# A change to a kernel

A Trainium2 kernel in raw Bass. Each change is traced through the code before it is run; then its result is given, and at the end why.

## The inputs

From the reference program:

~~~python
D_MODEL = 1024
BATCH = 1
SEQ = 256
DEPTH = 1
DEC_BATCH = 8
DEC_SEQ = 1
PAST_LEN = 2048
PAGE_SIZE = 128
N_BRANCH = 4
BR_WIDTH = D_MODEL // 2
N_GROUPS = 4
GROUP_CH = BR_WIDTH // N_GROUPS
CHUNK = 128
CONV_B_WIDTH = 3
POOL_WINDOWS = (2, 4, 8, 16)
POOL_STATE = max(POOL_WINDOWS) - 1
CONF_WIDTH = 31
N_EXPERTS = 64
TOP_K = 8
N_EXPERT_GROUPS = 8
TOPK_GROUPS = 4
D_EXPERT = D_MODEL // 4
D_SHARED = D_EXPERT
ROUTED_SCALE = 2.5
EPS = 1e-6
A_COLS = 2 * BR_WIDTH
B_COLS = 3 * BR_WIDTH
C_COLS = BR_WIDTH
D_COLS = 2 * BR_WIDTH
G_COLS = N_BRANCH * D_MODEL
IN_COLS = A_COLS + B_COLS + C_COLS + D_COLS + G_COLS
IN_SPLITS = (A_COLS, A_COLS + B_COLS, A_COLS + B_COLS + C_COLS, A_COLS + B_COLS + C_COLS + D_COLS)
kernel_name = "hybrid_gated_conv_pool_chunkmlp_moe_decoder_step"
~~~

The reference program's inputs, by name, type and shape:

~~~text
x_prompt: float32 [1, 256, 1024]
x_sample: float32 [8, 1, 1024]
state_conv: float32 [1, 8, 2, 512]
state_pool: float32 [1, 8, 15, 512]
state_conf: float32 [1, 8, 30, 512]
c_prompt: float32 [1, 1024]
c_sample: float32 [8, 1024]
ada_w: float32 [1, 1024, 6144]
ada_b: float32 [1, 6144]
norm1_g: float32 [1, 1024]
norm2_g: float32 [1, 1024]
w_in: float32 [1, 1024, 8192]
sgu_ln_g: float32 [1, 512]
sgu_ln_b: float32 [1, 512]
sgu_w: float32 [1, 4, 128, 128]
sgu_b: float32 [1, 4, 128]
conv_w: float32 [1, 3, 512]
pool_w: float32 [1, 4, 128, 128]
pool_scale: float32 [1, 512]
conf_w: float32 [1, 31, 512]
conf_b: float32 [1, 512]
conf_ln_g: float32 [1, 512]
conf_ln_b: float32 [1, 512]
w_branch: float32 [1, 4, 512, 1024]
w_out: float32 [1, 1024, 1024]
router_w: float32 [1, 1024, 64]
router_bias: float32 [1, 64]
e_gate: float32 [1, 64, 1024, 256]
e_up: float32 [1, 64, 1024, 256]
e_down: float32 [1, 64, 256, 1024]
s_gate: float32 [1, 1024, 256]
s_up: float32 [1, 1024, 256]
s_down: float32 [1, 256, 1024]
final_g: float32 [1024]
~~~

## The kernel

This version passes the check below. Parts that the changes do not touch are left out, as marked.

~~~python
from contextlib import ExitStack
import numpy as np
import concourse.bass as bass
from concourse import mybir
F32 = mybir.dt.float32
F32R = mybir.dt.float32r
I32 = mybir.dt.int32
ALU = mybir.AluOpType
ACT = mybir.ActivationFunctionType
AX = mybir.AxisListType
P = 128
D = 1024
KT = D // P
# ... lines 14 to 16 left out
NS = 8
TOK = SEQ + NS
TILES = [(0, P), (P, P), (2 * P, NS)]
NC_ROWS = NS + 1
HC, HP, HF = 2, 15, 30
NE = 64
NG = 8
TOPG = 4
FE = D // 4
EPS = 1e-6
ROUTED_SCALE = 2.5
BLK = 512
UNIT = BLK // 2
RING = 4
NBANK = 8
# ... lines 32 to 102 left out
        return "z", j, 2 * h + q
    return "zg", (j - 8) // 2, 4 * (j % 2) + 2 * h + q
BIG = 4096.0
CAP = P
# ... lines 107 to 112 stand in the diff
                      conv_w, pool_w, pool_scale, conf_w, conf_b, conf_ln_g, conf_ln_b,
                      w_branch, w_out, router_w, router_bias, e_gate, e_up, e_down,
                      s_gate, s_up, s_down, final_g,
                      y_prompt, y_sample, conv_p, pool_p, conf_p, conv_s, pool_s, conf_s, chunk_v_s,
                      h_table, y_even, y_odd):
    with ExitStack() as ctx:
        def sb(name, shape, dt=F32):
            return ctx.enter_context(nc.sbuf_tensor(name, shape, dt))
        twins = {}
        def sb_twin(name, shape):
            t = sb(name, shape)
            at = nc.sbuf_base - 4 * int(np.prod(shape[1:]))
            twins[name] = nc.alloc_sbuf_tensor_at(name + "_r", shape, F32R, offset=at)
            return t
        def as_r(ap):
            return bass.AP(tensor=twins[ap.tensor.name], offset=ap.offset, ap=ap.ap)
        def sem(name):
            return ctx.enter_context(nc.semaphore(name))
        psum = ctx.enter_context(nc.psum_tensor("psum", [P, NBANK, 512], F32))
# ... lines 132 to 151 left out
        confH = take(CT * NS * HF).rearrange("p (c s h) -> p c s h", c=CT, h=HF)
        x_sb = sb("x_sb", [P, 3, D])
        xn = sb_twin("xn", [P, 3, D])
        hT = sb_twin("hT", [P, KT, TOK])
# ... lines 156 to 162 stand in the diff
        sgub = mid[:, 3616:4128].rearrange("p (g q) -> p g q", g=CT)
# ... lines 164 to 171 stand in the diff
        rtb = sb("rtb", [P, NE])
        cT = sb("cT", [P, KT, NC_ROWS])
        prm = sb("prm", [P, CT, NPROW])
        S1 = sb("S1", [P, KT, NC_ROWS])
# ... lines 176 to 209 left out
        hTf = hT[:, :, :].rearrange("p k t -> p (k t)")
# ... lines 211 to 213 left out
        st_conf, st_conv, st_pool = st_rows[:, 0, :], st_rows[:, 1, :], bc[:, 1, 0:BR]
        y_rows = mT[:, :, :].rearrange("p k t -> p (k t)")[:, 0:2 * D].rearrange("p (b d) -> p b d", b=2)
        xg = [xn[:, 0, :], xn[:, 1, :], xn[:, 2, :], bc[:, 2, :]]
# ... lines 217 to 219 left out
        stat = xnf[:, 0:2 * TOK].rearrange("p (a t) -> p a t", a=2)
        hT_hi = xnf[:, 784:784 + KT * TOK].rearrange("p (k t) -> p k t", k=KT)
        y_hi = early[:, AT_CGP:AT_CGP + CT * TOK].rearrange("p (c t) -> p c t", c=CT)
        m_hi = sg
# ... lines 224 to 248 stand in the diff
        scattered = [sem(f"scattered{b}") for b in range(2)]
        gu_full = [sem(f"gu_full{s}") for s in range(UNROLL)]
        down_full = [sem(f"down_full{s}") for s in range(UNROLL)]
        def col(c, r, n=P):
            return prm[0:n, c, r:r + 1]
        def await_full(eng, name):
            b, before = bank_of(name)
            eng.wait_ge(bank_full[b], before + 1)
            return psum[:, b, :]
        def free(ins, name):
            return ins.then_inc(bank_free[bank_of(name)[0]], 1)
        def await_freed(eng, name):
            b, before = bank_of(name)
            eng.wait_ge(bank_free[b], before + 1)
        def need(eng, sem_, value):
            if not isinstance(value, int) or value > 0:
                eng.wait_ge(sem_, value)
# ... lines 266 to 282 left out
            n = KT * UNIT // 2
            return high_room(u)[:, q * n:(q + 1) * n].rearrange("p (k n) -> p k n", k=CT if u[0] == "br" else KT)
        def await_unit(eng, u):
            i = UNIT_AT[u]
# ... lines 287 to 292 stand in the diff
        fin_y = wexp[:, 0:1, :].rearrange("p s n -> p (s n)").rearrange("p (t a d) -> p t a d", t=3, a=2)
        def extra_passes(eng, step):
            eng.wait_ge(S["cnt_ready"], 1)
            longest = eng.value_load(cnt_i[0:1, 0:1], min_val=0, max_val=TOK)
            with eng.If(longest > CAP):
                for r in range(1, ROUNDS):
                    with eng.Fori(0, NE) as e:
                        step(r, e, NE * (r - 1) + e)
        block = ctx.enter_context(nc.Block())
        @block.sync
        def _(sp):
            for i, u in enumerate(UNITS):
                if i >= RING:
                    await_full(sp, last_job(UNITS[i - RING], 1))
                sp.dma_start(unit_view(u), unit_source(*u)).then_inc(ring_full[i % RING], 16)
                if u == ("ada", 5, 1):
                    await_full(sp, "modT")
                    sp.dma_start(mod[:, :], ada_b[0:1, 2 * D:].to_broadcast([NC_ROWS, 4 * D])).then_inc(S["ld_mod2"], 16)
            sp.wait_ge(S["consts"], 2)
            for table in (y_even, y_odd):
                for t0, p, a in ((0, P, 2), (SEQ, NS, 1)):
                    sp.dma_start(table[t0:t0 + p * a].rearrange("(p a) (b c) -> p (a b) c", p=p, c=P),
                                 zeros[0:p, :].unsqueeze(1).to_broadcast([p, a * KT, P])).then_inc(S["tables_zero"], 16)
            await_full(sp, ("mix", MIX_ORDER[-1], 1))
            sp.dma_start(wexp[:, 1, 0:2048], s_gate[0].rearrange("(p k) f -> p (k f)", k=KT)).then_inc(S["sh_load"], 16)
            sp.dma_start(wexp[:, 1, 2048:4096], s_up[0].rearrange("(p k) f -> p (k f)", k=KT)).then_inc(S["sh_load"], 16)
            sp.dma_start(wexp[:, 1, 4096:6144], s_down[0].rearrange("(p j) n -> p (j n)", j=2)).then_inc(S["sh_load"], 16)
            def load_expert(e, s):
                sp.dma_start(wexp[:, s, 0:2048], gate_v[e]).then_inc(gu_full[s], 16)
                sp.dma_start(wexp[:, s, 2048:4096], up_v[e]).then_inc(gu_full[s], 16)
                sp.dma_start(wexp[:, s, 4096:6144], down_v[e]).then_inc(down_full[s], 16)
            load_expert(0, 0)
            load_expert(2, 2)
            load_expert(3, 3)
            await_full(sp, ("sy", 2, 1))
# ... lines 328 to 334 stand in the diff
                        sp.dma_start(wexp[:, s, base:base + n], view[bass.ds(UNROLL * i + s, 1)].rearrange("e p n -> (e p) n")).then_inc(f, 16)
            def extra(r, e, n):
# ... lines 337 to 343 stand in the diff
                for a, table in enumerate((y_even, y_odd)):
                    sp.dma_start(fin_y[0:n, t, a], table[t0:t0 + n]).then_inc(fin_ld[t], 16)
            for t, (t0, n) in enumerate(TILES):
                sp.wait_ge(S["fin_ready"], t + 1)
                dst = y_sample[:, 0, :] if t == 2 else y_prompt[0, t0:t0 + n, :]
                sp.dma_start(dst, x_sb[0:n, t, :]).then_inc(S["out_done"], 16)
            sp.wait_ge(S["out_done"], 3 * 16)
        @block.gpsimd
        def _(pool):
            n_chain = [0]
            def link(ins):
                n_chain[0] += 1
                ins.then_inc(S["pool_chain"], 1)
                pool.wait_ge(S["pool_chain"], n_chain[0])
# ... lines 358 to 367 left out
            g.affine_select(out=ident[:], in_=ident[:], compare_op=ALU.not_equal, fill=1.0, base=0,
                            pattern=[[-1, P]], channel_multiplier=1).then_inc(S["consts"], 1)
# ... lines 370 to 385 left out
            g.memset(sc[:], 0.0).then_inc(S["consts"], 1)
# ... lines 387 to 393 left out
            for c, u in enumerate(SPLIT):
                for q in range(2):
                    pool.wait_ge(S["w_hi"], 2 * c + q + 1)
                    g.tensor_tensor(out=as_r(low(u, q)), in0=low(u, q), in1=as_r(high(u, q)).bitcast(F32),
                                    op=ALU.subtract).then_inc(S["w_lo"], 1)
            for m, t in enumerate(MIX_ORDER):
                t0, n = TILES[t]
                pool.wait_ge(S["h2_ready"], m + 1)
                g.dma_start(h_table[t0:t0 + n], xn[0:n, t, :]).then_inc(S["h2_stored"], 16)
            pool.wait_ge(S["x2_ready"], 6)
            g.dma_start(fing, final_g.rearrange("(a d) -> a d", a=1).to_broadcast([P, D])).then_inc(S["ld_fin"], 16)
            pool.wait_ge(S["h2_stored"], 3 * 16)
            pool.wait_ge(S["tables_zero"], 4 * 16)
# ... lines 407 to 416 left out
            def scatter(i, j):
                e = UNROLL * i + j
                pool.wait_ge(S["scatter_row_ready"], e + 1)
                need(pool, scattered[j % 2], 16 * (2 * i + j // 2))
                pool.wait_ge(S["ys_act"], e + 1)
                pool.wait_ge(S["ys_dve"], e + 1)
                pool.sem_inc(S["dma_may_go"], 1)
# ... lines 424 to 435 stand in the diff
            body(0, first=True)
# ... lines 437 to 442 stand in the diff
            def extra(r, e, n):
                pool.wait_ge(S["x_idx"], n + 1)
                pool.sem_inc(S["dma_may_go"], 1)
                g.indirect_dma_start(out=xg[0], out_offset=None, in_=h_table,
                                     in_offset=bass.IndirectOffsetOnAxis(ap=idx[:, 0, 0:1].bitcast(mybir.dt.uint32), axis=0),
                                     bounds_check=last_token, oob_is_err=False).then_inc(S["x_gat"], 16)
                pool.wait_ge(S["x_y"], n + 1)
                pool.sem_inc(S["dma_may_go"], 1)
                g.indirect_dma_start(out=y_even, out_offset=bass.IndirectOffsetOnAxis(ap=idx[:, 0, 0:1].bitcast(mybir.dt.uint32), axis=0),
                                     in_=y_rows[:, 0, :], in_offset=None,
                                     bounds_check=last_token, oob_is_err=False, compute_op=ALU.add).then_inc(S["x_sc"], 16)
                pool.wait_ge(S["x_sc"], 16 * n + 16)
            extra_passes(pool, extra)
            pool.sem_inc(S["moe_done"], 1)
            for t in (1, 2):
                n = TILES[t][1]
                pool.wait_ge(fin_ld[t], 2 * 16)
                g.tensor_tensor(out=fin_y[0:n, t, 0], in0=fin_y[0:n, t, 0], in1=fin_y[0:n, t, 1], op=ALU.add).then_inc(S["fin_sum"], 1)
            pool.wait_ge(S["states_done"], 3 * 16)
            pool.wait_ge(S["v_stored"], 16)
            pool.wait_ge(S["st_stored"], 6 * 16)
        @block.tensor
        def _(pe):
            mm = nc.tensor.matmul
# ... lines 467 to 479 left out
            def mm3(out, a, b, start, stop):
                for x, y in ((0, 0), (0, 1), (1, 0)):
                    last = mm(out, a[x], b[y], start=start and x == y == 0, stop=stop and x == 1)
                return last
# ... lines 484 to 608 left out
            def turn_h(t):
                t0, n = TILES[t]
# ... lines 611 to 616 left out
            for m, t in enumerate(MIX_ORDER):
                t0, n = TILES[t]
# ... lines 619 to 636 left out
            pe.wait_ge(S["sh_load"], 48)
# ... lines 638 to 643 left out
            pe.wait_ge(S["sel_ready"], 1)
# ... lines 645 to 652 left out
            def token_list(i, j):
                e = UNROLL * i + j
                pe.wait_ge(S["oh_ready"], e + 1)
# ... lines 656 to 660 left out
                last.then_inc(S["list_done"], 1)
            claim("lists")
            token_list(0, 0)
            await_freed(pe, ("shared_up", 1))
            for m, (t, h) in enumerate([(t, h) for t in range(3) for h in range(2)]):
                t0, n = TILES[t]
                out = claim(("sy", t, h))
                for f in range(2):
                    last = mm(out[0:n, :], sh_actT[:, f, t0:t0 + n], w_dn[1][:, f, h * BLK:(h + 1) * BLK], start=(f == 0), stop=(f == 1))
                full(last, ("sy", t, h))
                if m < UNROLL - 1:
                    token_list(0, m + 1)
            for name in JOBS[-6:] + ["slot"]:
                await_freed(pe, name)
# ... lines 675 to 696 stand in the diff
                need(pe, S["actT_ready"], e)
                for h in range(2):
                    last = turn(psum[:, 2, h * P:(h + 1) * P], act[:, j % 2, h:FE:2], P)
                last.then_inc(S["tact_done"], 1)
# ... lines 701 to 722 stand in the diff
                        down(pi, pj)
                    if not last:
                        token_list(i + 1, j)
            turn_rows(0, 0)
            body(0, first=True)
            with pe.Fori(1, NE // UNROLL - 1) as i:
                body(i)
            body(NE // UNROLL - 1, last=True)
            turn_act(NE // UNROLL - 1, UNROLL - 1)
            down(NE // UNROLL - 1, UNROLL - 1)
            def extra(r, e, n):
                pe.wait_ge(S["x_oh"], n + 1)
                for t in range(3):
                    rhs = tab[:, t, :, :].rearrange("p e c -> p (e c)")[:, bass.ds(2 * e, 2)]
                    last = mm(psum[:, LIST_BANK, 0:2], oh[:, 0, t, :], rhs, start=(t == 0), stop=(t == 2))
                last.then_inc(S["x_list"], 1)
                pe.wait_ge(S["x_gat"], 16 * n + 16)
                for k in range(KT):
                    last = turn(psum[:, 5 + k // 4, (k % 4) * P:(k % 4 + 1) * P], xg[0][:, k:D:KT], P)
                last.then_inc(S["x_xt"], 1)
# ... lines 743 to 749 stand in the diff
                    last = turn(psum[:, 2, h * P:(h + 1) * P], act[:, 0, h:FE:2], P)
                last.then_inc(S["x_tact"], 1)
# ... lines 752 to 758 stand in the diff
        def _(ac):
            n_chain = [0]
            def link(ins):
                n_chain[0] += 1
                ins.then_inc(S["act_chain"], 1)
                ac.wait_ge(S["act_chain"], n_chain[0])
            def load(dst, src, name):
                ac.dma_start(dst, src).then_inc(S[name], 16)
            F = nc.scalar.activation
# ... lines 768 to 791 left out
            ac.wait_ge(S["ld_c"], 32)
            F(crow[:, :], crow[:, :], ACT.Silu).then_inc(S["c_silu"], 1)
            def row_norm(src_sem, value, done):
# ... lines 795 to 798 left out
                F(st[:, :, 1], st[:, :, 0], ACT.Sqrt, scale=1.0 / D, bias=epsc[:, 0:1]).then_inc(done, 1)
            ac.wait_ge(S["consts"], 2)
# ... lines 801 to 870 left out
            def split_y(n, k):
# ... lines 872 to 879 left out
                F(as_r(y_hi), ybr[:, k], ACT.Copy).then_inc(S["y_hi_ready"], 1)
            for n, k in enumerate(BR_ORDER):
                if k == 0:
                    await_freed(ac, "cmean")
                    F(tmpT[:, :, :], dcv[:, :, :], ACT.Square).then_inc(S["sq_ready"], 1)
                if k == 3:
                    b = await_full(ac, "cvar")
                    free(F(stat[:, 0, :], b[:, 0:TOK], ACT.Sqrt, bias=epsc[:, 0:1]), "cvar")
                    ac.wait_ge(S["dn_ready"], 1)
                    for c in range(CT):
                        F(ybr[:, 3, c, :], dcv[:, c, :], ACT.Silu, scale=col(c, R_CLNG), bias=col(c, R_CLNB)).then_inc(S["yd_ready"], 1)
                split_y(n, k)
                for d in range(KT):
                    while_pe_on("win", 8 + 2 * k + d // 4, d // 2 % 2, d % 2)
                    b = await_full(ac, ("zg", k, d))
                    if n:
                        await_freed(ac, ("pr", BR_ORDER[n - 1], d))
# ... lines 897 to 900 left out
            for half in range(2):
                for d in range(4 * half, 4 * half + 4):
                    ac.wait_ge(S["mrg_ready"], d + 1)
                    F(as_r(m_hi[:, d, :]), mT[:, d, :], ACT.Copy).then_inc(S["m_hi_ready"], 1)
                split_until(2 * SPLIT_AT["out", 1, half] + 2)
            def h2_out(t):
                t0, n = TILES[t]
                for h in range(2):
                    b = await_full(ac, ("h2T", t, h))
                    free(F(hT[:, 4 * h:4 * h + 4, t0:t0 + n], b[:, 0:4 * n].rearrange("p (k c) -> p k c", k=4), ACT.Copy), ("h2T", t, h))
            for m, t in enumerate(MIX_ORDER):
                t0, n = TILES[t]
                ac.wait_ge(S["x2_ready"], 2 * m + 2)
                link(F(xn[0:n, t, :], x_sb[0:n, t, :], ACT.Square, accum_out=st[0:n, t, 0:1]))
                F(st[0:n, t, 1:2], st[0:n, t, 0:1], ACT.Sqrt, scale=1.0 / D, bias=epsc[0:n, 0:1]).then_inc(S["x2_sq"], 1)
# ... lines 916 to 918 left out
            b = await_full(ac, "logit")
            for t, (t0, n) in enumerate(TILES):
                last = F(sc[0:n, t, :], b[0:n, t * NE:(t + 1) * NE], ACT.Sigmoid)
            free(last, "logit")
# ... lines 923 to 973 stand in the diff
                link(F(xn[0:n, t, :], x_sb[0:n, t, :], ACT.Square, accum_out=st[0:n, t, 0:1]))
                F(st[0:n, t, 1:2], st[0:n, t, 0:1], ACT.Sqrt, scale=1.0 / D, bias=epsc[0:n, 0:1]).then_inc(S["fin_sq"], 1)
        @block.vector
        def _(ve):
            n_chain = [0]
            V = nc.vector
            def mark(ins):
                n_chain[0] += 1
                ins.then_inc(S["dve_chain"], 1)
                return n_chain[0]
            def link(ins):
                ve.wait_ge(S["dve_chain"], mark(ins))
            ve.wait_ge(S["consts"], 2)
# ... lines 987 to 992 left out
            ve.wait_ge(S["x_sq"], 1)
            link(V.reciprocal(st[:, :, 2], st[:, :, 1]))
            for t, (t0, n) in enumerate(TILES):
                V.tensor_scalar(xn[0:n, t, :], x_sb[0:n, t, :], st[0:n, t, 2:3], None, ALU.mult).then_inc(S["x_norm"], 1)
            b = await_full(ve, "cT")
            free(V.tensor_copy(cT[:].rearrange("p k r -> p (k r)"), b[:, 0:KT * NC_ROWS]), "cT")
            b = await_full(ve, "prow0")
            free(V.tensor_copy(prm[:].rearrange("p c r -> p (c r)"), b[:, 0:CT * NPROW]), "prow0")
            b = await_full(ve, "wsT")
            free(V.tensor_copy(wsT.rearrange("p g q -> p (g q)"), b[:, :]), "wsT")
            ve.wait_ge(S["ld_param"], NPARAM * 16)
            for c in range(CT):
                last = V.tensor_scalar(wdiag[:, c, :], ident[0:NS, 0:NS], w00[:, c:c + 1], None, ALU.mult)
            last.then_inc(S["ws_ready"], 1)
            for n, (dst, rows) in enumerate(((convH.rearrange("p c s h -> p c (s h)"), NS * HC),
# ... lines 1008 to 1010 left out
                b = await_full(ve, ("hist", n))
                free(V.tensor_copy(dst, b[:, 0:CT * rows].rearrange("p (c r) -> p c r", c=CT)), ("hist", n))
            def ada_out(j):
                for h in range(2):
                    b = await_full(ve, ("ada", j, h))
# ... lines 1016 to 1033 left out
                V.tensor_tensor(hT[:, k, SEQ:TOK], hT[:, k, SEQ:TOK], S1[:, k, 0:NS], ALU.add).then_inc(S["h_ready"], 1)
            for k in range(KT):
                ve.wait_ge(S["h_hi"], k + 1)
                V.tensor_tensor(as_r(hT[:, k, :]), hT[:, k, :], as_r(hT_hi[:, k, :]).bitcast(F32), ALU.subtract).then_inc(S["h_split"], 1)
# ... lines 1038 to 1091 left out
                V.scalar_tensor_tensor(ybr[:, 2, c, SEQ:], part, 1.0 / win, new, ALU.mult, ALU.subtract).then_inc(S["pooled_ready"], 1)
# ... lines 1093 to 1102 left out
                V.tensor_tensor(ybr[:, 0, c, :], ybr[:, 0, c, :], tmpT[:, c, :], ALU.mult).then_inc(S["ya_ready"], 1)
# ... lines 1104 to 1122 left out
                    V.scalar_tensor_tensor(mod[:, 2 * D:3 * D], mod[:, 2 * D:3 * D], 1.0, bc[0:NC_ROWS, 2, :], ALU.add, ALU.mult).then_inc(S["g2_rows"], 1)
# ... lines 1124 to 1131 left out
            for n, k in enumerate(BR_ORDER):
# ... lines 1133 to 1139 left out
                    V.tensor_tensor(dcv[:, :, :], dcv[:, :, :], stat[:, 1:2, :].to_broadcast([P, CT, TOK]), ALU.mult).then_inc(S["dn_ready"], 1)
                ve.wait_ge(S["y_hi_ready"], n + 1)
                V.tensor_tensor(as_r(ybr[:, k]), ybr[:, k], as_r(y_hi).bitcast(F32), ALU.subtract).then_inc(S["y_split"], 1)
                for d in range(KT):
# ... lines 1144 to 1147 left out
                    else:
                        free(V.tensor_tensor(sg[:, d, :], b[:, 0:TOK], sg[:, d, :], ALU.mult), ("pr", k, d))
                        await_freed(ve, ("pr", k, d))
                        ins = V.tensor_tensor(mT[:, d, :], mT[:, d, :], sg[:, d, :], ALU.add)
# ... lines 1152 to 1159 left out
                V.tensor_tensor(as_r(mT[:, d, :]), mT[:, d, :], as_r(m_hi[:, d, :]).bitcast(F32), ALU.subtract).then_inc(S["m_split"], 1)
            def rows_of(i, t, n, a, b):
                return mod[0:n, i * D + a:i * D + b] if t == 2 else bc[0:n, i, a:b]
            await_freed(ve, ("bc", 0, 1))
            await_freed(ve, ("bc", 2, 1))
            for m, t in enumerate(MIX_ORDER):
                t0, n = TILES[t]
# ... lines 1167 to 1205 left out
            V.tensor_tensor(sel[:], sel[:], valid[:].unsqueeze(2).to_broadcast([P, 3, NE]), ALU.mult).then_inc(S["sel_ready"], 1)
            ve.wait_ge(S["sel_ready"], 1)
# ... lines 1208 to 1213 left out
            b = await_full(ve, "slot")
# ... lines 1215 to 1217 left out
            await_freed(ve, "slot")
            V.tensor_copy(cnt_i[:], cnt_f[:]).then_inc(S["cnt_ready"], 1)
            def one_hot(i, j):
# ... lines 1221 to 1225 left out
                last.then_inc(S["oh_ready"], 1)
            def list_out(i, j):
                e = UNROLL * i + j
                ve.wait_ge(S["list_done"], e + 1)
                need(ve, S["scatter_row_ready"], e - 3)
                need(ve, S["act_ready"], e - 3)
                V.tensor_scalar(idx[:, j, :], psum[:, LIST_BANK, 0:1], BIG, None, ALU.add)
                V.tensor_copy(gcol[:, j, :], psum[:, LIST_BANK, 1:2]).then_inc(S["lst_ready"], 1)
            def keep_scatter_row(i, j):
                e = UNROLL * i + j
# ... lines 1236 to 1246 stand in the diff
                need(ve, S["tact_done"], e - 1)
                V.scalar_tensor_tensor(act[:, j % 2, :], psum[:, j % 2, FE:2 * FE], gcol[:, j, :], silu[:, j % 2, :],
# ... lines 1249 to 1292 stand in the diff
                    last = V.tensor_scalar(oh[:, 0, t, :], iota_f[:], posm[:, t, bass.ds(e, 1)], float(-CAP * r), ALU.subtract, ALU.is_equal)
                last.then_inc(S["x_oh"], 1)
                ve.wait_ge(S["x_list"], n + 1)
# ... lines 1296 to 1302 stand in the diff
                V.tensor_copy(y_rows[:, 0, :].rearrange("p (b n) -> p b n", b=2), psum[:, 3:5, :]).then_inc(S["x_y"], 1)
                ve.wait_ge(S["x_sc"], 16 * n + 16)
            extra_passes(ve, extra)
            for t, (t0, n) in enumerate(TILES):
                if t == 0:
                    ve.wait_ge(fin_ld[t], 2 * 16)
                    link(V.tensor_tensor(fin_y[0:n, t, 0], fin_y[0:n, t, 0], fin_y[0:n, t, 1], ALU.add))
                else:
                    ve.wait_ge(S["fin_sum"], t)
                link(V.tensor_tensor(fin_y[0:n, t, 0], fin_y[0:n, t, 0], rows_of(3, t, n, 0, D), ALU.mult))
                V.tensor_tensor(x_sb[0:n, t, :], x_sb[0:n, t, :], fin_y[0:n, t, 0], ALU.add).then_inc(S["fin_red"], 1)
            ve.wait_ge(S["ld_fin"], 16)
            for t, (t0, n) in enumerate(TILES):
                ve.wait_ge(S["fin_sq"], t + 1)
                link(V.reciprocal(st[0:n, t, 2:3], st[0:n, t, 1:2]))
                V.scalar_tensor_tensor(x_sb[0:n, t, :], x_sb[0:n, t, :], st[0:n, t, 2:3], fing[0:n, :], ALU.mult, ALU.mult).then_inc(S["fin_ready"], 1)
# ... lines 1319 to 1342 left out
~~~

## The check

Each version is built for the chip and then run in the instruction-level simulator with its race detector on. The run must end, and the outputs must be finite and agree with the reference within bounds. A version can fail by a data race, a semaphore race, a deadlock, NaN or inf, wrong values, a read of memory that it has not written, or a refusal by the build. The simulator fills memory that was never written with NaN and refuses most reads of bytes that still belong to an earlier tile.

## Change 1, to the kernel above

~~~diff
--- before.py
+++ after.py
@@ -107,6 +107,7 @@
 ROUNDS = -(-TOK // CAP)
 UNROLL = 4
 NPARAM = 8
+PIECE = 2 * 2 * FE
 SLOTF = 2 * KT * FE + 2 * D
 def bass_decoder_step(nc, x_prompt, x_sample, state_conv, state_pool, state_conf, c_prompt, c_sample,
                       ada_w, ada_b, norm1_g, norm2_g, w_in, sgu_ln_g, sgu_ln_b, sgu_w, sgu_b,
@@ -156,7 +157,7 @@
         mod = sb("mod", [NC_ROWS, 4 * D])
         bc = sb("bc", [P, 4, D])
         mT = sb_twin("mT", [P, KT, TOK])
-        mid = sb("mid", [P, 5 * D + 64])
+        mid = sb_twin("mid", [P, 5 * D + 64])
         dcv = mid[:, 0:CT * TOK].rearrange("p (c t) -> p c t", c=CT)
         v_sb = mid[:, 1056:2592].rearrange("p (t c) -> p t c", t=3)
         lnv = mid[:, 2592:3616].rearrange("p (a c) -> p a c", a=2)
@@ -164,8 +165,9 @@
         poolw = mid[:, 4128:4640].rearrange("p (g q) -> p g q", g=CT)
         wsT = mid[:, 4640:5152].rearrange("p (g q) -> p g q", g=CT)
         crow = mid[0:NC_ROWS, 0:D]
-        shared = mid[:, 0:3 * D].rearrange("p (t d) -> p t d", t=3)
-        xgT = mid[:, 3 * D:5 * D].rearrange("p (b k c) -> p b k c", b=2, k=KT)
+        piece_rooms = [mid[:, n * PIECE:(n + 1) * PIECE] for n in range(3)]
+        xgT_hi = mid[:, 3 * D:4 * D].rearrange("p (k c) -> p k c", k=KT)
+        xgT_lo = mid[:, 4 * D:5 * D].rearrange("p (k c) -> p k c", k=KT)
         w00 = sb("w00", [NS, CT])
         wdiag = sb("wdiag", [NS, CT, NS])
         rtw = sb("rtw", [P, KT, NE])
@@ -224,25 +226,27 @@
         spare_hi = [early[:, AT_GLUP:AT_GLUP + KT * UNIT], early[:, AT_YBR1:AT_YBR1 + KT * UNIT]]
         silu = hTf[:, 0:512].rearrange("p (b f) -> p b f", b=2)
         act = hTf[:, 512:1024].rearrange("p (b f) -> p b f", b=2)
-        actT = hTf[:, 1024:1536].rearrange("p (b j c) -> p b j c", b=2, j=2)
+        actT_hi = hTf[:, 1024:1536].rearrange("p (b j c) -> p b j c", b=2, j=2)
+        actT_lo = hTf[:, 1536:2048].rearrange("p (b j c) -> p b j c", b=2, j=2)
         mTf = mT[:, :, :].rearrange("p k t -> p (k t)")
         sh_silu = mTf[:, 0:2 * TOK].rearrange("p (j t) -> p j t", j=2)
         sh_actT = mTf[:, 2 * TOK:4 * TOK].rearrange("p (j t) -> p j t", j=2)
+        sh_part = mTf[:, 1056:1056 + BLK]
         fing = bc[:, 0, :]
         oh = bc[:, 1, 0:6 * P].rearrange("p (b t c) -> p b t c", b=2, t=3)
         bank_full = [sem(f"bank_full{b}") for b in range(NBANK)]
         bank_free = [sem(f"bank_free{b}") for b in range(NBANK)]
         ring_full = [sem(f"ring_full{s}") for s in range(RING)]
-        names = """cnt_ready ld_mod2 consts tables_zero sh_load dn_done x_xt x_w moe_done
+        names = """cnt_ready ld_mod2 consts tables_zero sh_load down_done x_xt x_w moe_done
                    fin_ready out_done pool_chain ld_stage wg_masked states_done w_hi w_lo h2_ready
                    h2_stored x2_ready ld_fin lst_ready xt_done dma_may_go scatter_row_ready ys_act ys_dve
-                   x_idx x_gat x_y x_sc fin_sum v_stored st_stored c_silu x_norm
-                   h_split v_ready ws_ready ld_param pooled_ready g2_rows dconv_ready sq_ready y_split
-                   m_split sel_ready oh_ready list_done xgt_act xgt_dve act_ready gu_done actT_ready
-                   tact_done x_oh x_list x_xgt x_gu x_act x_tact x_actT x_dn
-                   act_chain ld_c ld_x x_sq h_ready h_hi v_mean v_std ya_ready
-                   y_hi_ready dn_ready yd_ready mrg_ready m_hi_ready x2_sq silu_ready x_silu fin_red
-                   fin_sq dve_chain ld_mod sg_used""".split()
+                   down_hi down_lo x_idx x_gat x_y x_sc fin_sum v_stored st_stored
+                   c_silu x_norm h_split v_ready ws_ready ld_param pooled_ready g2_rows dconv_ready
+                   sq_ready y_split m_split sel_ready oh_ready list_done xgt_lo act_ready up_lo
+                   up_done actT_ready tact_done x_oh x_list x_xgt x_gu x_act x_tact
+                   x_actT x_dn act_chain ld_c ld_x x_sq h_ready h_hi v_mean
+                   v_std ya_ready y_hi_ready dn_ready yd_ready mrg_ready m_hi_ready x2_sq up_hi
+                   xgt_hi actT_hi_ready silu_ready x_silu fin_red fin_sq dve_chain ld_mod sg_used""".split()
         S = {n: sem(n) for n in names}
         fin_ld = [sem(f"fin_ld{t}") for t in range(3)]
         gathered = [sem(f"gathered{b}") for b in range(UNROLL)]
@@ -287,6 +291,16 @@
             eng.wait_ge(ring_full[i % RING], 16 * (i // RING + 1))
         w_gu = [wexp[:, s, 0:4096].rearrange("p (a k f) -> p k a f", a=2, k=KT) for s in range(UNROLL)]
         w_dn = [wexp[:, s, 4096:6144].rearrange("p (j n) -> p j n", j=2) for s in range(UNROLL)]
+        def piece(j, n):
+            return w_gu[j][:, 2 * n:2 * n + 2] if n < 4 else w_dn[j][:, :, (n - 4) * BLK:(n - 3) * BLK]
+        def piece_hi(e_is, n):
+            if n < 4:
+                room = piece_rooms[(n if e_is == "first" else n + 1) % 3]
+                return room.rearrange("p (k a f) -> p k a f", k=2, a=2)
+            room = piece_rooms[(n - 3 if e_is == "last" else n + 1) % 3]
+            return room.rearrange("p (j n) -> p j n", j=2)
+        def place(e):
+            return "first" if isinstance(e, int) and e == 0 else "last" if isinstance(e, int) and e == NE - 1 else None
         gate_v = e_gate[0].rearrange("e (p k) f -> e p (k f)", k=KT)
         up_v = e_up[0].rearrange("e (p k) f -> e p (k f)", k=KT)
         down_v = e_down[0].rearrange("e (p j) n -> e p (j n)", j=2)
@@ -328,7 +342,7 @@
             load_expert(1, 1)
             with sp.Fori(1, NE // UNROLL) as i:
                 for s in range(UNROLL):
-                    sp.wait_ge(S["dn_done"], UNROLL * i + (s - 3))
+                    sp.wait_ge(S["down_done"], 2 * UNROLL * i + 2 * (s - 3))
                     for w, base, f, n in ((e_gate, 0, gu_full[s], 2048), (e_up, 2048, gu_full[s], 2048),
                                           (e_down, 4096, down_full[s], 2048)):
                         view = {0: gate_v, 2048: up_v, 4096: down_v}[base]
@@ -337,7 +351,7 @@
                 sp.wait_ge(S["x_xt"], n + 1)
                 for at, view in ((0, gate_v), (2048, up_v), (4096, down_v)):
                     sp.dma_start(wexp[:, 0, at:at + 2048], view[bass.ds(e, 1)].rearrange("e p n -> (e p) n")).then_inc(S["x_w"], 16)
-            sp.wait_ge(S["dn_done"], NE)
+            sp.wait_ge(S["down_done"], 2 * NE)
             extra_passes(sp, extra)
             sp.wait_ge(S["moe_done"], 1)
             for t, (t0, n) in enumerate(TILES):
@@ -424,12 +438,19 @@
                 g.indirect_dma_start(out=(y_even, y_odd)[j % 2], out_offset=bass.IndirectOffsetOnAxis(ap=scatter_row[:, j, :].bitcast(mybir.dt.uint32), axis=0),
                                      in_=y_rows[:, j % 2, :], in_offset=None,
                                      bounds_check=last_token, oob_is_err=False, compute_op=ALU.add).then_inc(scattered[j % 2], 16)
+            def down_low(i, j):
+                e = UNROLL * i + j
+                for f in range(2):
+                    hi, lo = piece_hi(place(e), 4 + f), piece(j, 4 + f)
+                    pool.wait_ge(S["down_hi"], 2 * e + f + 1)
+                    g.tensor_tensor(out=as_r(lo), in0=lo, in1=as_r(hi).bitcast(F32), op=ALU.subtract).then_inc(S["down_lo"], 1)
             await_full(pool, ("h2T", MIX_ORDER[-1], 1))
             for j in range(UNROLL):
                 gather(0, j)
             def body(i, first=False, last=False):
                 for j in range(UNROLL):
                     if not (first and j == 0):
+                        down_low(i if j else i - 1, (j - 1) % UNROLL)
                         scatter(i if j else i - 1, (j - 1) % UNROLL)
                     if not last:
                         gather(i + 1, j)
@@ -437,6 +458,7 @@
             with pool.Fori(1, NE // UNROLL - 1) as i:
                 body(i)
             body(NE // UNROLL - 1, last=True)
+            down_low(NE // UNROLL - 1, UNROLL - 1)
             scatter(NE // UNROLL - 1, UNROLL - 1)
             pool.wait_ge(scattered[0], 16 * (NE // 2))
             pool.wait_ge(scattered[1], 16 * (NE // 2))
@@ -675,22 +697,23 @@
             def turn_rows(i, j):
                 e = UNROLL * i + j
                 pe.wait_ge(gathered[j], 16 * (i + 1))
-                need(pe, S["xgt_act"], e)
-                need(pe, S["xgt_dve"], e)
+                need(pe, S["xgt_lo"], e)
                 for k in range(KT):
                     last = turn(psum[:, 5 + k // 4, (k % 4) * P:(k % 4 + 1) * P], xg[j][:, k:D:KT], P)
                 last.then_inc(S["xt_done"], 1)
-            def up(i, j, ks):
-                e = UNROLL * i + j
-                if ks[0] == 0:
-                    pe.wait_ge(gu_full[j], 32 * (i + 1))
-                    pe.wait_ge(S["xgt_act"], e + 1)
-                    pe.wait_ge(S["xgt_dve"], e + 1)
+            def up(i, j, pieces):
+                e = UNROLL * i + j
+                if pieces[0] == 0:
+                    pe.wait_ge(S["xgt_lo"], e + 1)
                     need(pe, S["act_ready"], e - 1)
-                for k in ks:
-                    last = mm(psum[:, j % 2, :], xgT[:, j % 2, k, :], w_gu[j][:, k], start=(k == 0), stop=(k == KT - 1))
-                if ks[-1] == KT - 1:
-                    last.then_inc(S["gu_done"], 1)
+                for n in pieces:
+                    pe.wait_ge(S["up_lo"], 4 * e + n + 1)
+                    hi, lo = as_r(piece_hi(place(e), n)), as_r(piece(j, n))
+                    for kk in range(2):
+                        k = 2 * n + kk
+                        last = mm3(psum[:, j % 2, :].rearrange("p (a f) -> p a f", a=2), [as_r(xgT_hi[:, k, :]), as_r(xgT_lo[:, k, :])],
+                                   [hi[:, kk], lo[:, kk]], start=(k == 0), stop=(k == KT - 1))
+                    last.then_inc(S["up_done"], 1)
             def turn_act(i, j):
                 e = UNROLL * i + j
                 pe.wait_ge(S["act_ready"], e + 1)
@@ -701,22 +724,22 @@
             def down(i, j):
                 e = UNROLL * i + j
                 pe.wait_ge(S["actT_ready"], e + 1)
-                pe.wait_ge(down_full[j], 16 * (i + 1))
-                need(pe, S["ys_act"], e)
-                need(pe, S["ys_dve"], e)
                 for h in range(2):
+                    pe.wait_ge(S["down_lo"], 2 * e + h + 1)
+                    need(pe, S["ys_dve" if h else "ys_act"], e)
+                    hi, lo = as_r(piece_hi(place(e), 4 + h)), as_r(piece(j, 4 + h))
                     for f in range(2):
-                        last = mm(psum[:, 3 + h, :], actT[:, j % 2, f, :], w_dn[j][:, f, h * BLK:(h + 1) * BLK],
-                                  start=(f == 0), stop=(f == 1))
-                last.then_inc(S["dn_done"], 1)
+                        last = mm3(psum[:, 3 + h, :], [as_r(actT_hi[:, j % 2, f, :]), as_r(actT_lo[:, j % 2, f, :])],
+                                   [hi[:, f, :], lo[:, f, :]], start=(f == 0), stop=(f == 1))
+                    last.then_inc(S["down_done"], 1)
             def body(i, first=False, last=False):
                 for j in range(UNROLL):
                     prev = not (first and j == 0)
                     pi, pj = (i if j else i - 1), (j - 1) % UNROLL
-                    up(i, j, range(0, 4))
+                    up(i, j, (0, 1))
                     if prev:
                         turn_act(pi, pj)
-                    up(i, j, range(4, KT))
+                    up(i, j, (2, 3))
                     if not (last and j == UNROLL - 1):
                         turn_rows(i if j < 3 else i + 1, (j + 1) % UNROLL)
                     if prev:
@@ -743,7 +766,7 @@
                 pe.wait_ge(S["x_xgt"], n + 1)
                 pe.wait_ge(S["x_w"], 48 * n + 48)
                 for k in range(KT):
-                    last = mm(psum[:, 0, :], xgT[:, 0, k, :], w_gu[0][:, k], start=(k == 0), stop=(k == KT - 1))
+                    last = mm(psum[:, 0, :], xgT_hi[:, k, :], w_gu[0][:, k], start=(k == 0), stop=(k == KT - 1))
                 last.then_inc(S["x_gu"], 1)
                 pe.wait_ge(S["x_act"], n + 1)
                 for h in range(2):
@@ -752,7 +775,7 @@
                 pe.wait_ge(S["x_actT"], n + 1)
                 for h in range(2):
                     for f in range(2):
-                        last = mm(psum[:, 3 + h, :], actT[:, 0, f, :], w_dn[0][:, f, h * BLK:(h + 1) * BLK], start=(f == 0), stop=(f == 1))
+                        last = mm(psum[:, 3 + h, :], actT_hi[:, 0, f, :], w_dn[0][:, f, h * BLK:(h + 1) * BLK], start=(f == 0), stop=(f == 1))
                 last.then_inc(S["x_dn"], 1)
             extra_passes(pe, extra)
         @block.scalar
@@ -923,51 +946,79 @@
             for j in range(2):
                 b = await_full(ac, ("shared_gate", j))
                 free(F(sh_silu[:, j, :], b[:, 0:TOK], ACT.Silu), ("shared_gate", j))
-            for t, (t0, n) in enumerate(TILES):
-                for h in range(2):
-                    b = await_full(ac, ("sy", t, h))
-                    free(F(shared[0:n, t, h * BLK:(h + 1) * BLK], b[0:n, :], ACT.Copy), ("sy", t, h))
-            def rows_out(i, j):
+            def up_high(i, j, n):
+                e = UNROLL * i + j
+                if n == 0:
+                    ac.wait_ge(gu_full[j], 32 * (i + 1))
+                if n in (0, 3):
+                    need(ac, S["up_done"], 4 * e + (n + 1) % 4)
+                else:
+                    need(ac, S["down_done"], 2 * e + n - 4)
+                F(as_r(piece_hi(place(e), n)), piece(j, n), ACT.Copy).then_inc(S["up_hi"], 1)
+            def down_high(i, j, f):
+                e = UNROLL * i + j
+                if f == 0:
+                    ac.wait_ge(down_full[j], 16 * (i + 1))
+                if place(e) != "last":
+                    ac.wait_ge(S["up_done"], 4 * e + 6 + f)
+                elif f == 0:
+                    ac.wait_ge(S["up_done"], 4 * e + 4)
+                else:
+                    ac.wait_ge(S["down_done"], 2 * e - 1)
+                F(as_r(piece_hi(place(e), 4 + f)), piece(j, 4 + f), ACT.Copy).then_inc(S["down_hi"], 1)
+            def rows_high(i, j):
                 e = UNROLL * i + j
                 ac.wait_ge(S["xt_done"], e + 1)
-                need(ac, S["gu_done"], e - 1)
-                F(xgT[:, j % 2, 0:4, :], psum[:, 5, :].rearrange("p (k c) -> p k c", k=4), ACT.Copy).then_inc(S["xgt_act"], 1)
-            def act_turned(i, j):
+                need(ac, S["up_done"], 4 * e)
+                F(as_r(xgT_hi), psum[:, 5:7, :].rearrange("p b (k c) -> p (b k) c", k=4), ACT.Copy).then_inc(S["xgt_hi"], 1)
+            def act_high(i, j):
                 e = UNROLL * i + j
                 ac.wait_ge(S["tact_done"], e + 1)
-                need(ac, S["dn_done"], e - 1)
-                F(actT[:, j % 2], psum[:, 2, 0:2 * P].rearrange("p (h c) -> p h c", h=2), ACT.Copy).then_inc(S["actT_ready"], 1)
+                need(ac, S["down_done"], 2 * e - 2)
+                F(as_r(actT_hi[:, j % 2]), psum[:, 2, 0:2 * P].rearrange("p (h c) -> p h c", h=2), ACT.Copy).then_inc(S["actT_hi_ready"], 1)
             def y_out(i, j):
                 e = UNROLL * i + j
-                ac.wait_ge(S["dn_done"], e + 1)
+                ac.wait_ge(S["down_done"], 2 * e + 1)
                 need(ac, scattered[j % 2], 16 * (2 * i + j // 2))
                 F(y_rows[:, j % 2, 0:BLK], psum[:, 3, :], ACT.Copy).then_inc(S["ys_act"], 1)
             def body(i, first=False, last=False):
                 for j in range(UNROLL):
                     prev = not (first and j == 0)
+                    more = not (last and j == UNROLL - 1)
                     pi, pj = (i if j else i - 1), (j - 1) % UNROLL
+                    ni, nj = (i if j < 3 else i + 1), (j + 1) % UNROLL
                     e = UNROLL * i + j
+                    up_high(i, j, 3)
                     if prev:
-                        act_turned(pi, pj)
-                    ac.wait_ge(S["gu_done"], e + 1)
+                        down_high(pi, pj, 0)
+                        act_high(pi, pj)
+                        down_high(pi, pj, 1)
+                    ac.wait_ge(S["up_done"], 4 * e + 4)
                     need(ac, S["act_ready"], e - 1)
                     F(silu[:, j % 2, :], psum[:, j % 2, 0:FE], ACT.Silu).then_inc(S["silu_ready"], 1)
-                    if not (last and j == UNROLL - 1):
-                        rows_out(i if j < 3 else i + 1, (j + 1) % UNROLL)
+                    if more:
+                        up_high(ni, nj, 0)
+                        rows_high(ni, nj)
+                        up_high(ni, nj, 1)
+                        up_high(ni, nj, 2)
                     if prev:
                         y_out(pi, pj)
-            rows_out(0, 0)
+            for n in range(3):
+                up_high(0, 0, n)
+            rows_high(0, 0)
             body(0, first=True)
             with ac.Fori(1, NE // UNROLL - 1) as i:
                 body(i)
             body(NE // UNROLL - 1, last=True)
-            act_turned(NE // UNROLL - 1, UNROLL - 1)
+            down_high(NE // UNROLL - 1, UNROLL - 1, 0)
+            act_high(NE // UNROLL - 1, UNROLL - 1)
+            down_high(NE // UNROLL - 1, UNROLL - 1, 1)
             y_out(NE // UNROLL - 1, UNROLL - 1)
             def extra(r, e, n):
                 ac.wait_ge(S["x_gu"], n + 1)
                 F(silu[:, 0, :], psum[:, 0, 0:FE], ACT.Silu).then_inc(S["x_silu"], 1)
                 ac.wait_ge(S["x_tact"], n + 1)
-                F(actT[:, 0], psum[:, 2, 0:2 * P].rearrange("p (h c) -> p h c", h=2), ACT.Copy).then_inc(S["x_actT"], 1)
+                F(actT_hi[:, 0], psum[:, 2, 0:2 * P].rearrange("p (h c) -> p h c", h=2), ACT.Copy).then_inc(S["x_actT"], 1)
             extra_passes(ac, extra)
             for t, (t0, n) in enumerate(TILES):
                 ac.wait_ge(S["fin_red"], t + 1)
@@ -1236,11 +1287,21 @@
                 ve.wait_ge(S["lst_ready"], e + 1)
                 need(ve, scattered[j % 2], 16 * (2 * i + j // 2 - 1))
                 V.tensor_copy(scatter_row[:, j, :], idx[:, j, :]).then_inc(S["scatter_row_ready"], 1)
-            def rows_out(i, j):
-                e = UNROLL * i + j
-                ve.wait_ge(S["xt_done"], e + 1)
-                need(ve, S["gu_done"], e - 1)
-                V.tensor_copy(xgT[:, j % 2, 4:8, :], psum[:, 6, :].rearrange("p (k c) -> p k c", k=4)).then_inc(S["xgt_dve"], 1)
+            def up_low(i, j, n):
+                e = UNROLL * i + j
+                hi, lo = piece_hi(place(e), n), piece(j, n)
+                ve.wait_ge(S["up_hi"], 4 * e + n + 1)
+                V.tensor_tensor(as_r(lo), lo, as_r(hi).bitcast(F32), ALU.subtract).then_inc(S["up_lo"], 1)
+            def rows_low(i, j):
+                e = UNROLL * i + j
+                ve.wait_ge(S["xgt_hi"], e + 1)
+                V.tensor_tensor(as_r(xgT_lo), psum[:, 5:7, :].rearrange("p b (k c) -> p (b k) c", k=4), as_r(xgT_hi).bitcast(F32),
+                                ALU.subtract).then_inc(S["xgt_lo"], 1)
+            def act_low(i, j):
+                e = UNROLL * i + j
+                ve.wait_ge(S["actT_hi_ready"], e + 1)
+                V.tensor_tensor(as_r(actT_lo[:, j % 2]), psum[:, 2, 0:2 * P].rearrange("p (h c) -> p h c", h=2),
+                                as_r(actT_hi[:, j % 2]).bitcast(F32), ALU.subtract).then_inc(S["actT_ready"], 1)
             def gated(i, j):
                 e = UNROLL * i + j
                 ve.wait_ge(S["silu_ready"], e + 1)
@@ -1249,44 +1310,59 @@
                                        ALU.mult, ALU.mult).then_inc(S["act_ready"], 1)
             def y_out(i, j):
                 e = UNROLL * i + j
-                ve.wait_ge(S["dn_done"], e + 1)
+                ve.wait_ge(S["down_done"], 2 * e + 2)
                 need(ve, scattered[j % 2], 16 * (2 * i + j // 2))
                 V.tensor_copy(y_rows[:, j % 2, BLK:2 * BLK], psum[:, 4, :]).then_inc(S["ys_dve"], 1)
             def body(i, first=False, last=False):
                 for j in range(UNROLL):
                     prev = not (first and j == 0)
                     pi, pj = (i if j else i - 1), (j - 1) % UNROLL
+                    ni, nj = (i if j < 3 else i + 1), (j + 1) % UNROLL
+                    up_low(i, j, 2)
                     if not last:
                         one_hot(i + 1, j)
+                    up_low(i, j, 3)
+                    if prev:
+                        act_low(pi, pj)
                     keep_scatter_row(i, j)
                     gated(i, j)
                     if not (last and j == UNROLL - 1):
-                        rows_out(i if j < 3 else i + 1, (j + 1) % UNROLL)
+                        up_low(ni, nj, 0)
+                        rows_low(ni, nj)
+                        up_low(ni, nj, 1)
                     if prev:
                         y_out(pi, pj)
                     if not last:
                         list_out(i + 1, j)
-                    if first and j < 3:
-                        t, n = j, TILES[j][1]
-                        await_freed(ve, ("sy", t, 1))
-                        await_freed(ve, ("bc", 3, 1))
-                        link(V.tensor_tensor(shared[0:n, t, :], shared[0:n, t, :], rows_of(3, t, n, 0, D), ALU.mult))
-                        V.tensor_tensor(x_sb[0:n, t, :], x_sb[0:n, t, :], shared[0:n, t, :], ALU.add)
+            def take_shared(t, h):
+                n = TILES[t][1]
+                a = slice(h * BLK, (h + 1) * BLK)
+                b = await_full(ve, ("sy", t, h))
+                free(V.tensor_tensor(sh_part[0:n, :], b[0:n, :], rows_of(3, t, n, a.start, a.stop), ALU.mult), ("sy", t, h))
+                await_freed(ve, ("sy", t, h))
+                link(V.tensor_tensor(x_sb[0:n, t, a], x_sb[0:n, t, a], sh_part[0:n, :], ALU.add))
             one_hot(0, 0)
             for j in range(2):
                 b = await_full(ve, ("shared_up", j))
                 await_freed(ve, ("shared_gate", j))
                 free(V.tensor_tensor(sh_actT[:, j, :], b[:, 0:TOK], sh_silu[:, j, :], ALU.mult), ("shared_up", j))
             one_hot(0, 1)
+            await_freed(ve, ("bc", 3, 1))
             for j in range(UNROLL):
                 list_out(0, j)
                 if j < 2:
                     one_hot(0, j + 2)
-            rows_out(0, 0)
+                take_shared(j // 2, j % 2)
+            take_shared(2, 0)
+            take_shared(2, 1)
+            up_low(0, 0, 0)
+            rows_low(0, 0)
+            up_low(0, 0, 1)
             body(0, first=True)
             with ve.Fori(1, NE // UNROLL - 1) as i:
                 body(i)
             body(NE // UNROLL - 1, last=True)
+            act_low(NE // UNROLL - 1, UNROLL - 1)
             y_out(NE // UNROLL - 1, UNROLL - 1)
             def extra(r, e, n):
                 for t in range(3):
@@ -1296,7 +1372,7 @@
                 V.tensor_scalar(idx[:, 0, :], psum[:, LIST_BANK, 0:1], BIG, None, ALU.add)
                 V.tensor_copy(gcol[:, 0, :], psum[:, LIST_BANK, 1:2]).then_inc(S["x_idx"], 1)
                 ve.wait_ge(S["x_xt"], n + 1)
-                V.tensor_copy(xgT[:, 0, :, :], psum[:, 5:7, :].rearrange("p b (k c) -> p (b k) c", k=4)).then_inc(S["x_xgt"], 1)
+                V.tensor_copy(xgT_hi[:, :, :], psum[:, 5:7, :].rearrange("p b (k c) -> p (b k) c", k=4)).then_inc(S["x_xgt"], 1)
                 ve.wait_ge(S["x_silu"], n + 1)
                 V.scalar_tensor_tensor(act[:, 0, :], psum[:, 0, FE:2 * FE], gcol[:, 0, :], silu[:, 0, :], ALU.mult, ALU.mult).then_inc(S["x_act"], 1)
                 ve.wait_ge(S["x_dn"], n + 1)
~~~

### Trace

**Step 1. The hunks, in order.**
- `PIECE = 2 * 2 * FE` is 1024 floats.
- `mid` gets an F32R twin. `shared` and the two-slot `xgT` give way to `piece_rooms` (3 × 1024 columns), `xgT_hi` (3072:4096) and `xgT_lo` (4096:5120).
- `actT` becomes `actT_hi`/`actT_lo` in `hTf` 1024:2048. `sh_part` is `mTf` 1056:1568.
- Semaphores: `dn_done`, `gu_done`, `xgt_act`, `xgt_dve` go. `up_hi`, `up_lo`, `up_done`, `down_hi`, `down_lo`, `down_done`, `xgt_hi`, `xgt_lo`, `actT_hi_ready` come.
- `piece`, `piece_hi`, `place` choose the weight piece and one of three rooms.
- SP: slot reload waits on `down_done` at two counts per expert.
- Pool: `down_low` subtracts high halves of the down weights.
- PE: `up` takes four pieces and `down` two halves, each by `mm3`; banks 0/1 and 3/4.
- PE extra passes: renamed operands.
- ACT: `up_high`, `down_high`, `rows_high`, `act_high`; the loop that copied `sy` is dropped.
- DVE: `up_low`, `rows_low`, `act_low`, `take_shared`; extra pass renamed.

**Step 2. Space and operands.** The twin is placed by `alloc_sbuf_tensor_at` over `mid` itself, so it adds no bytes. Columns end at 5120 of 5184. `actT_lo` ends at 2048 and `hT` holds 8 × 264 = 2112. `sh_part` ends at 1568 of 2112. Pool's `tensor_tensor` touches only SBUF, and `rows_low` has one PSUM input and one SBUF input, which the Trainium skill's PSUM page allows (at most one PSUM tensor input for VectorE). Whether `wexp` has a twin is left out.

**Step 3. Which room does each piece take?** For e = 0, pieces 0..3 take n % 3 = 0, 1, 2, 0. For a middle e they take (n + 1) % 3 = 1, 2, 0, 1. Down pieces 4, 5 take 2, 0, except for e = 63, where n − 3 gives 1, 2. ACT's order from expert 1 on is p0(e) 1, p1(e) 2, p2(e) 0, p3(e) 1, d4(e−1) 2, d5(e−1) 0, p0(e+1) 1. At the start it is 0, 1, 2, 0, then p0(1) 1. At the end d5(62) takes 0, then d4(63) 1 and d5(63) 2. Rooms rotate by three throughout, so each write must follow the PE's use of the write three places back.

**Step 4. Which count does each reuse need?** The PE adds one to `up_done` per piece, after `pe.wait_ge(S["up_lo"], 4 * e + n + 1)`, so `up_done` covers the low-half reader as well.
- p1(e), room 2, follows d4(e−2): `down_done` 2(e−2) + 1 = 2e − 3. The code has 2e + 1 − 4, equal.
- p2(e), room 0, follows d5(e−2): 2e − 2. The code has 2e − 2, equal.
- d4(e−1), room 2, follows p1(e): `up_done` 4e + 2. The code gives 4(e−1) + 6 = 4e + 2, equal; d5 gives 4e + 3, equal.
- d4(63), room 1, follows p3(63): 4·63 + 4, equal. d5(63), room 2, follows d4(62): 125 = 2·63 − 1, equal.
- p0(e), room 1, follows p3(e−1): 4e is needed. p3(e), room 1, follows p0(e): 4e + 1 is needed.

For those last two the code is `need(ac, S["up_done"], 4 * e + (n + 1) % 4)`. With n = 0 the remainder is 1 % 4 = 1, giving 4e + 1. With n = 3 it is 4 % 4 = 0, giving 4e. The two values come out exchanged.

**Step 5. What does n = 0 do at e = 0?** ACT reaches `for n in range(3): up_high(0, 0, n)`. At n = 0 it waits on `gu_full[0]` for 32, which `load_expert(0, 0)` supplies with two DMAs. Then comes `need(ac, S["up_done"], 1)`. `need` skips only an integer that is not positive; 1 is positive, so the wait is issued.

Who can bring `up_done` to 1? The only printed increment is in the PE's `up`, `last.then_inc(S["up_done"], 1)`. The first call is `up(0, 0, (0, 1))`. It waits on `xgt_lo` ≥ 1, then on `up_lo` ≥ 1.
- `up_lo` is raised by DVE's `up_low(0, 0, 0)`, after `ve.wait_ge(S["up_hi"], 1)`.
- `up_hi` is raised by the ACTIVATE that stands behind ACT's wait.
- `xgt_lo` is raised by `rows_low`, after `xgt_hi`, which comes from `rows_high(0, 0)`, later still in ACT's stream.

So ACT waits for the PE, the PE for DVE, and DVE for ACT. ACT's program cannot pass the wait to reach the increment. No timing changes this.

**Step 6. Could another path raise `up_done`?** `extra_passes` uses `x_gu`, and sits after all of this on every engine. The name `up_done` is new with this diff, so older unseen blocks have no cause to increment it. The cycle stands. For later experts the value 4e + 1 would be just as self-referential.

**Step 7. n = 3, briefly.** The weak count 4e would let p3(e) overwrite room 1 before p0(e) is multiplied. That would be a race, but p3(0) is issued only after the n = 0 wait that never ends, so it is not reached.

**Step 8. Does something before the stall fail?** `take_shared` waits for `sy` full, frees it, waits for the freed count and links its add, so `sh_part` is rewritten only after its reader. `sh_part` starts at 1056, where `sh_actT` ends. Its overlap with `y_rows` slot 1 (1024:2048) matters only to `y_out`, which comes after `down_done`. DVE performs all of `take_shared` before `up_low(0, 0, 0)` blocks it. ACT does not write the piece rooms at all before stalling, so older users of `mid` are not disturbed. No earlier failure shows in the printed lines.

**Step 9. Other waits.** SP's first dynamic reload, i = 1, s = 0, waits for `down_done` ≥ 8 − 6 = 2, which is expert 0 complete. The value is right, but it never arrives. Pool's `down_low(0, 0)` waits for `down_hi` 1, also behind ACT. All engines come to rest on waits.

**Step 10. Weighing.** The certain fault is ACT's first `up_high(0, 0, 0)`, waiting for a PE piece that needs that very call's output. The possible race on room 1 lies behind it and cannot occur first. The forecast is a deadlock at the start of the expert loop.

Verdict before the run: it deadlocks (chance of passing: 2 in 100).

### Result

The version deadlocked.

~~~text
DeadlockException: Deadlock detected!
simulate(): machine quiescent with 23 timeline(s) still parked — deadlock:
  core 0 I-3917: parked on SemWait { wait: SyncWait { sync_type: semaphore, id: 171, ant_name: Some("xgt_lo"), wait_mode: sem_ge_imm, wait_value: Some(1), wait_reg: None }, receive_overhead_ns: 12 }
  core 0 I-5519: parked on SemWait { wait: SyncWait { sync_type: semaphore, id: 174, ant_name: Some("up_done"), wait_mode: sem_ge_imm, wait_value: Some(1), wait_reg: None }, receive_overhead_ns: 8 }
  core 0 I-568: parked on SemWait { wait: SyncWait { sync_type: semaphore, id: 141, ant_name: Some("lst_ready"), wait_mode: sem_ge_imm, wait_value: Some(5), wait_reg: None }, receive_overhead_ns: 8 }
  core 0 I-6990: parked on SemWait { wait: SyncWait { sync_type: semaphore, id: 200, ant_name: Some("up_hi"), wait_mode: sem_ge_imm, wait_value: Some(1), wait_reg: None }, receive_overhead_ns: 7 }
[cut]
~~~

## Trying a fix

Steps 4 and 5 found it: `up_done` at 1 is ACT's wait in `up_high(0, 0, 0)`, `xgt_lo` at 1 the PE's, `up_hi` at 1 DVE's. Repair the exchanged remainder: piece 0 needs 4e, piece 3 needs 4e + 1.

~~~diff
--- before.py
+++ after.py
@@ -952,5 +952,5 @@
                     ac.wait_ge(gu_full[j], 32 * (i + 1))
                 if n in (0, 3):
-                    need(ac, S["up_done"], 4 * e + (n + 1) % 4)
+                    need(ac, S["up_done"], 4 * e + n // 3)
                 else:
                     need(ac, S["down_done"], 2 * e + n - 4)
~~~

With `n // 3`, expert 0's piece 0 asks for 0 and `need` skips it. Piece 3 asks for 4e + 1, which the PE reaches with piece 0, so both the cycle and the room race close. Pieces 1 and 2 of expert 1 have non-positive counts but follow ACT's wait for 4. The remaining risk is a hidden race in the newly reached loop, or an older user of `mid` in left-out lines; the printed counts agree. Chance of passing: 88 in 100.

The patched version passed the check.

The run confirms that the exchanged counts caused the deadlock and that the expert loop completes; the patched version was not run on a chip. The patch cures the fault with counts that cover each reuse and gives up no part of the change. The forecast's "both the cycle and the room race close" is half false: by the printed counts there was no race, since piece 3 followed piece 0's wait for 4e + 1 in ACT's stream.

## Why change 1 failed

The rule is that a wait must not need an increment that only work behind that same wait can produce. It comes from the code and the message. The Trainium skill's page on hangs lists unsatisfiable semaphore waits as a cause of hangs, so a chip would hang too; not run. Before the change the PE read the weights directly after `gu_full`, with no rooms to reuse, and the waits in `rows_out` named `e - 1`, which `need` skips at the start.

The trace in hindsight. Steps 4 and 5 decided it: the exchanged counts, then the ring ACT, PE, DVE.

Step 9 is false in "Pool's `down_low(0, 0)` waits for `down_hi` 1": at j = 0 of the first body `down_low` is skipped and `gather(1, 0)` comes first, so Pool never reaches it. The printed park on `lst_ready` 5 likely is that gather, whose lines are left out.

Step 4's "p0(e), room 1, follows p3(e−1)" fails at e = 1: p3(0) used room 0, and room 1 last held p1(0), needing 2; the count 4 still covers that. The same step's "p1(e), room 2, follows d4(e−2)" and the line for p2(e) fail at e = 1 too: rooms 2 and 0 last held p2(0) and p3(0), needing 3 and 4, and `down_done` gives no wait there; ACT's earlier wait for `up_done` 4, before the Silu of expert 0, covers both. The line for p3(e) names room 1, which fails at e = 0: both pieces take room 0 there, with the same count.

Step 7's race, which step 10 repeats as possible, is not there by the printed counts: `up_high` for n = 3 comes after n = 0 of the same expert in ACT's stream, so ACT would already have passed the wait for 4e + 1. It would appear only if the n = 0 count alone were mended; in the patched version n = 3 itself waits for 4e + 1. Step 2 left the `wexp` twin open; the pass settles that for the check.

To carry over. When a rotating buffer's reuse wait is written as one formula for several pieces, evaluate it for each piece at the first trip and at a general one, and check that no wait needs a count which only the work behind that same wait can produce.
